# Reordering of the latent turn and the row weighting in the per-unit loops of the sample attention, on the tensor and vector engines

A Trainium2 kernel in raw Bass, reviewed for correctness before it was run.

## The reference

~~~python
import math, functools
import jax, jax.numpy as jnp
from jax import lax
import numpy as np
D_MODEL = 1024
BATCH = 1
SEQ = 512
DEPTH = 2
DEC_BATCH = 8
DEC_SEQ = 1
PAST_LEN = 4096
PAGE_SIZE = 128
N_MIXERS = 2
N_MLA_LAYERS = (DEPTH + 1) // 2
N_DIL_LAYERS = DEPTH // 2
MLA_HEADS = 16
MLA_NOPE = 64
MLA_ROPE = 32
MLA_VDIM = 64
MLA_Q_LORA = 384
MLA_KV_LORA = 256
ROPE_THETA = 10000.0
MLA_BLOCK_Q = 128
DIL_GROUPS = ((128, 1), (512, 4), (2048, 16))
DIL_HEADS = 8
DIL_HEAD_DIM = 64
D_FF = 4 * D_MODEL
EPS = 1e-6
NEG_INF = -1e30
kernel_name = "mla_dilated_swa_hybrid_step"
def rmsnorm(x, g):
    xf = x.astype(jnp.float32)
    y = xf * lax.rsqrt(jnp.mean(xf * xf, axis=-1, keepdims=True) + EPS)
    return (y * g.astype(jnp.float32)).astype(x.dtype)
def rope(x, pos):
    half = MLA_ROPE // 2
    inv = ROPE_THETA ** (-jnp.arange(half, dtype=jnp.float32) / half)
    ang = pos.astype(jnp.float32)[:, None] * inv[None, :]
    cos = jnp.cos(ang)[None, :, None, :]
    sin = jnp.sin(ang)[None, :, None, :]
    xf = x.astype(jnp.float32)
    x1, x2 = xf[..., :half], xf[..., half:]
    return jnp.concatenate([x1 * cos - x2 * sin, x1 * sin + x2 * cos], axis=-1).astype(x.dtype)
def sqrelu_ffn(h, w_up, w_down):
    return jnp.square(jax.nn.relu(h @ w_up)) @ w_down
def mla_project(x, pos, w_dq, g_q, w_uq, w_dkv, g_kv):
    B, T, _ = x.shape
    c_q = rmsnorm(x @ w_dq, g_q)
    q = (c_q @ w_uq).reshape(B, T, MLA_HEADS, MLA_NOPE + MLA_ROPE)
    q_nope = q[..., :MLA_NOPE]
    q_pe = rope(q[..., MLA_NOPE:], pos)
    kv_a = x @ w_dkv
    c_kv = rmsnorm(kv_a[..., :MLA_KV_LORA], g_kv)
    k_pe = rope(kv_a[..., None, MLA_KV_LORA:], pos)[:, :, 0]
    return q_nope, q_pe, c_kv, k_pe
def mla_prompt(x, w_dq, g_q, w_uq, w_dkv, g_kv, w_uk, w_uv, w_o):
    B, S, _ = x.shape
    pos = jnp.arange(S)
    q_nope, q_pe, c_kv, k_pe = mla_project(x, pos, w_dq, g_q, w_uq, w_dkv, g_kv)
    k_nope = jnp.einsum("bsc,chn->bshn", c_kv, w_uk)
    v = jnp.einsum("bsc,chv->bshv", c_kv, w_uv)
    nb = S // MLA_BLOCK_Q
    qn_b = jnp.moveaxis(q_nope.reshape(B, nb, MLA_BLOCK_Q, MLA_HEADS, MLA_NOPE), 1, 0)
    qp_b = jnp.moveaxis(q_pe.reshape(B, nb, MLA_BLOCK_Q, MLA_HEADS, MLA_ROPE), 1, 0)
    scale = (MLA_NOPE + MLA_ROPE) ** -0.5
    key_pos = jnp.arange(S)
    def block(args):
        qn, qp, q0 = args
        s = jnp.einsum("bqhn,bkhn->bhqk", qn, k_nope) + jnp.einsum("bqhr,bkr->bhqk", qp, k_pe)
        s = s.astype(jnp.float32) * scale
        qpos = q0 + jnp.arange(MLA_BLOCK_Q)
        s = jnp.where(key_pos[None, :] <= qpos[:, None], s, NEG_INF)
        p = jax.nn.softmax(s, axis=-1).astype(v.dtype)
        return jnp.einsum("bhqk,bkhv->bqhv", p, v)
    o = lax.map(block, (qn_b, qp_b, jnp.arange(nb) * MLA_BLOCK_Q))
    o = jnp.moveaxis(o, 0, 1).reshape(B, S, MLA_HEADS * MLA_VDIM)
    return o @ w_o, c_kv, k_pe
def mla_sample(x, ckv_pool, kpe_pool, page_table, w_dq, g_q, w_uq, w_dkv, g_kv, w_uk, w_uv, w_o):
    B, T, _ = x.shape
    past = page_table.shape[1] * PAGE_SIZE
    pos = past + jnp.arange(T)
    q_nope, q_pe, c_kv, k_pe = mla_project(x, pos, w_dq, g_q, w_uq, w_dkv, g_kv)
    ckv_past = ckv_pool[page_table].reshape(B, past, MLA_KV_LORA)
    kpe_past = kpe_pool[page_table].reshape(B, past, MLA_ROPE)
    q_lat = jnp.einsum("bthn,chn->bthc", q_nope, w_uk)
    scale = (MLA_NOPE + MLA_ROPE) ** -0.5
    s_past = jnp.einsum("bthc,bkc->bhtk", q_lat, ckv_past) + jnp.einsum("bthr,bkr->bhtk", q_pe, kpe_past)
    s_new = jnp.einsum("bthc,bkc->bhtk", q_lat, c_kv) + jnp.einsum("bthr,bkr->bhtk", q_pe, k_pe)
    causal = jnp.tril(jnp.ones((T, T), dtype=bool))
    s_new = jnp.where(causal, s_new.astype(jnp.float32), NEG_INF)
    s = jnp.concatenate([s_past.astype(jnp.float32), s_new], axis=-1) * scale
    p = jax.nn.softmax(s, axis=-1).astype(c_kv.dtype)
    o_lat = jnp.einsum("bhtk,bkc->bthc", p[..., :past], ckv_past) + jnp.einsum("bhtk,bkc->bthc", p[..., past:], c_kv)
    o = jnp.einsum("bthc,chv->bthv", o_lat, w_uv).reshape(B, T, MLA_HEADS * MLA_VDIM)
    return o @ w_o, c_kv, k_pe
def alibi_slopes():
    return jnp.power(2.0, -8.0 * jnp.arange(1, DIL_HEADS + 1, dtype=jnp.float32) / DIL_HEADS)
def _to_sub(a, d):
    B, S = a.shape[:2]
    rest = a.shape[2:]
    a = a.reshape((B, S // d, d) + rest)
    return jnp.moveaxis(a, 2, 1).reshape((B * d, S // d) + rest)
def _from_sub(a, B, d, L):
    a = a[:, :L]
    rest = a.shape[2:]
    a = jnp.moveaxis(a.reshape((B, d, L) + rest), 1, 2)
    return a.reshape((B, L * d) + rest)
def dilated_group_prompt(q, k, v, dilation, span, slopes):
    B, S, H, E = q.shape
    L = S // dilation
    nb = -(-L // span)
    pad = nb * span - L
    z = B * dilation
    qs, ks, vs = _to_sub(q, dilation), _to_sub(k, dilation), _to_sub(v, dilation)
    qb = jnp.pad(qs, ((0, 0), (0, pad), (0, 0), (0, 0))).reshape(z, nb, span, H, E)
    def band(a):
        ap = jnp.pad(a, ((0, 0), (span, pad), (0, 0), (0, 0))).reshape(z, nb + 1, span, H, E)
        return jnp.concatenate([ap[:, :-1], ap[:, 1:]], axis=2)
    kb, vb = band(ks), band(vs)
    qi = jnp.arange(span)[:, None]
    ki = jnp.arange(2 * span)[None, :]
    dist = qi + span - ki
    key_sub = (jnp.arange(nb) * span - span)[:, None, None] + ki[None]
    valid = (dist >= 0) & (dist <= span) & (key_sub >= 0)
    scale = DIL_HEAD_DIM ** -0.5
    s = jnp.einsum("znqhe,znkhe->znhqk", qb, kb).astype(jnp.float32) * scale
    s = s - slopes[:, None, None] * (dist * dilation).astype(jnp.float32)
    s = jnp.where(valid[None, :, None], s, NEG_INF)
    m = jnp.max(s, axis=-1)
    e = jnp.exp(s - m[..., None])
    den = jnp.sum(e, axis=-1)
    o = jnp.einsum("znhqk,znkhe->znqhe", e, vb.astype(jnp.float32)).reshape(z, nb * span, H, E)
    m = jnp.swapaxes(m, 2, 3).reshape(z, nb * span, H)
    den = jnp.swapaxes(den, 2, 3).reshape(z, nb * span, H)
    return _from_sub(o, B, dilation, L), _from_sub(m, B, dilation, L), _from_sub(den, B, dilation, L)
def dilated_group_sample(q, k, v, buf, window, dilation, span, slopes):
    B, T, H, E = q.shape
    WB = buf.shape[1]
    kv_all = jnp.concatenate([buf, jnp.stack([k, v], axis=2).astype(buf.dtype)], axis=1)
    idx = WB + jnp.arange(T)[:, None] - dilation * jnp.arange(span + 1)[None, :]
    valid = idx >= 0
    g = kv_all[:, jnp.maximum(idx, 0)]
    scale = DIL_HEAD_DIM ** -0.5
    s = jnp.einsum("bthe,btihe->bhti", q, g[:, :, :, 0]).astype(jnp.float32) * scale
    s = s - slopes[:, None, None] * (dilation * jnp.arange(span + 1)).astype(jnp.float32)
    s = jnp.where(valid[None, None], s, NEG_INF)
    m = jnp.max(s, axis=-1)
    e = jnp.exp(s - m[..., None])
    den = jnp.sum(e, axis=-1)
    o = jnp.einsum("bhti,btihe->bthe", e, g[:, :, :, 1].astype(jnp.float32))
    keep = min(window, WB + T)
    new_buf = kv_all[:, WB + T - keep:]
    return o, jnp.swapaxes(m, 1, 2), jnp.swapaxes(den, 1, 2), new_buf
def merge_groups(parts):
    M = functools.reduce(jnp.maximum, [m for _, m, _ in parts])
    num = sum(o * jnp.exp(m - M)[..., None] for o, m, _ in parts)
    den = sum(dn * jnp.exp(m - M) for _, m, dn in parts)
    return num / den[..., None]
def dil_prompt(x, w_qkv, w_o):
    B, S, _ = x.shape
    qkv = (x @ w_qkv).reshape(B, S, len(DIL_GROUPS), 3, DIL_HEADS, DIL_HEAD_DIM)
    slopes = alibi_slopes()
    parts, bufs = [], []
    for gi, (window, dilation) in enumerate(DIL_GROUPS):
        q, k, v = qkv[:, :, gi, 0], qkv[:, :, gi, 1], qkv[:, :, gi, 2]
        parts.append(dilated_group_prompt(q, k, v, dilation, window // dilation, slopes))
        bufs.append(jnp.stack([k, v], axis=2)[:, S - min(window, S):])
    o = merge_groups(parts).astype(x.dtype).reshape(B, S, DIL_HEADS * DIL_HEAD_DIM)
    return o @ w_o, bufs
def dil_sample(x, bufs_in, w_qkv, w_o):
    B, T, _ = x.shape
    qkv = (x @ w_qkv).reshape(B, T, len(DIL_GROUPS), 3, DIL_HEADS, DIL_HEAD_DIM)
    slopes = alibi_slopes()
    parts, bufs = [], []
    for gi, (window, dilation) in enumerate(DIL_GROUPS):
        q, k, v = qkv[:, :, gi, 0], qkv[:, :, gi, 1], qkv[:, :, gi, 2]
        o, m, dn, nbuf = dilated_group_sample(q, k, v, bufs_in[gi], window, dilation, window // dilation, slopes)
        parts.append((o, m, dn))
        bufs.append(nbuf)
    o = merge_groups(parts).astype(x.dtype).reshape(B, T, DIL_HEADS * DIL_HEAD_DIM)
    return o @ w_o, bufs
def setup_inputs(seed: int = 0) -> dict:
    key = jax.random.key(seed)
    ks = jax.random.split(key, 24)
    f32 = jnp.float32
    n_pages = PAST_LEN // PAGE_SIZE
    n_used = DEC_BATCH * n_pages
    n_pool = n_used + n_used // 4
    def nrm(k, shape, scale=1.0):
        return jax.random.normal(k, shape, f32) * scale
    def gain(k, shape):
        return 1.0 + 0.01 * jax.random.normal(k, shape, f32)
    page_table = jax.random.permutation(ks[0], n_pool)[:n_used].reshape(DEC_BATCH, n_pages).astype(jnp.int32)
    dil_states = [nrm(ks[1 + gi], (N_DIL_LAYERS, DEC_BATCH, min(w, PAST_LEN), 2, DIL_HEADS, DIL_HEAD_DIM))
                  for gi, (w, d) in enumerate(DIL_GROUPS)]
    return {
        "x_prompt": nrm(ks[4], (BATCH, SEQ, D_MODEL)),
        "x_sample": nrm(ks[5], (DEC_BATCH, DEC_SEQ, D_MODEL)),
        "cache_mla_ckv": nrm(ks[6], (N_MLA_LAYERS, n_pool, PAGE_SIZE, MLA_KV_LORA)),
        "cache_mla_kpe": nrm(ks[7], (N_MLA_LAYERS, n_pool, PAGE_SIZE, MLA_ROPE)),
        "page_table": page_table,
        "state_dil_kv_w128": dil_states[0],
        "state_dil_kv_w512": dil_states[1],
        "state_dil_kv_w2048": dil_states[2],
        "mla_w_dq": nrm(ks[8], (N_MLA_LAYERS, D_MODEL, MLA_Q_LORA), D_MODEL ** -0.5),
        "mla_g_q": gain(ks[9], (N_MLA_LAYERS, MLA_Q_LORA)),
        "mla_w_uq": nrm(ks[10], (N_MLA_LAYERS, MLA_Q_LORA, MLA_HEADS * (MLA_NOPE + MLA_ROPE)), MLA_Q_LORA ** -0.5),
        "mla_w_dkv": nrm(ks[11], (N_MLA_LAYERS, D_MODEL, MLA_KV_LORA + MLA_ROPE), D_MODEL ** -0.5),
        "mla_g_kv": gain(ks[12], (N_MLA_LAYERS, MLA_KV_LORA)),
        "mla_w_uk": nrm(ks[13], (N_MLA_LAYERS, MLA_KV_LORA, MLA_HEADS, MLA_NOPE), MLA_KV_LORA ** -0.5),
        "mla_w_uv": nrm(ks[14], (N_MLA_LAYERS, MLA_KV_LORA, MLA_HEADS, MLA_VDIM), MLA_KV_LORA ** -0.5),
        "mla_w_o": nrm(ks[15], (N_MLA_LAYERS, MLA_HEADS * MLA_VDIM, D_MODEL), (MLA_HEADS * MLA_VDIM) ** -0.5),
        "dil_w_qkv": nrm(ks[16], (N_DIL_LAYERS, D_MODEL, len(DIL_GROUPS) * 3 * DIL_HEADS * DIL_HEAD_DIM), D_MODEL ** -0.5),
        "dil_w_o": nrm(ks[17], (N_DIL_LAYERS, DIL_HEADS * DIL_HEAD_DIM, D_MODEL), (DIL_HEADS * DIL_HEAD_DIM) ** -0.5),
        "norm_mix": gain(ks[18], (DEPTH, D_MODEL)),
        "norm_ffn": gain(ks[19], (DEPTH, D_MODEL)),
        "ffn_w_up": nrm(ks[20], (DEPTH, D_MODEL, D_FF), D_MODEL ** -0.5),
        "ffn_w_down": nrm(ks[21], (DEPTH, D_FF, D_MODEL), 0.5 * D_FF ** -0.5),
        "norm_final": gain(ks[22], (D_MODEL,)),
    }
def reference(x_prompt, x_sample, cache_mla_ckv, cache_mla_kpe, page_table,
              state_dil_kv_w128, state_dil_kv_w512, state_dil_kv_w2048,
              mla_w_dq, mla_g_q, mla_w_uq, mla_w_dkv, mla_g_kv, mla_w_uk, mla_w_uv, mla_w_o,
              dil_w_qkv, dil_w_o, norm_mix, norm_ffn, ffn_w_up, ffn_w_down, norm_final):
    dil_states = (state_dil_kv_w128, state_dil_kv_w512, state_dil_kv_w2048)
    xp, xs = x_prompt, x_sample
    ckv_p, kpe_p, ckv_s, kpe_s = [], [], [], []
    dil_p = [[] for _ in DIL_GROUPS]
    dil_s = [[] for _ in DIL_GROUPS]
    for layer in range(DEPTH):
        i = layer // N_MIXERS
        hp = rmsnorm(xp, norm_mix[layer])
        hs = rmsnorm(xs, norm_mix[layer])
        if layer % N_MIXERS == 0:
            w = (mla_w_dq[i], mla_g_q[i], mla_w_uq[i], mla_w_dkv[i], mla_g_kv[i], mla_w_uk[i], mla_w_uv[i], mla_w_o[i])
            yp, c_p, k_p = mla_prompt(hp, *w)
            ys, c_s, k_s = mla_sample(hs, cache_mla_ckv[i], cache_mla_kpe[i], page_table, *w)
            ckv_p.append(c_p); kpe_p.append(k_p); ckv_s.append(c_s); kpe_s.append(k_s)
        else:
            yp, bp = dil_prompt(hp, dil_w_qkv[i], dil_w_o[i])
            ys, bs = dil_sample(hs, [st[i] for st in dil_states], dil_w_qkv[i], dil_w_o[i])
            for gi in range(len(DIL_GROUPS)):
                dil_p[gi].append(bp[gi]); dil_s[gi].append(bs[gi])
        xp = xp + yp
        xs = xs + ys
        xp = xp + sqrelu_ffn(rmsnorm(xp, norm_ffn[layer]), ffn_w_up[layer], ffn_w_down[layer])
        xs = xs + sqrelu_ffn(rmsnorm(xs, norm_ffn[layer]), ffn_w_up[layer], ffn_w_down[layer])
    y_prompt = rmsnorm(xp, norm_final)
    y_sample = rmsnorm(xs, norm_final)
    return (y_prompt, y_sample,
            jnp.stack(ckv_p), jnp.stack(kpe_p), jnp.stack(ckv_s), jnp.stack(kpe_s),
            jnp.stack(dil_p[0]), jnp.stack(dil_p[1]), jnp.stack(dil_p[2]),
            jnp.stack(dil_s[0]), jnp.stack(dil_s[1]), jnp.stack(dil_s[2]))
_drawn_inputs = setup_inputs
def setup_inputs(seed=0):
    import zlib
    import numpy as np
    out = dict(_drawn_inputs(seed))
    spreads = {}
    factors = {'cache_mla_kpe': 3.712,
     'mla_g_q': 8.0,
     'mla_g_kv': 5.857,
     'norm_mix': 5.287,
     'norm_ffn': 7.055,
     'norm_final': 5.63}
    for name, (base, spread) in spreads.items():
        noise = np.random.default_rng([zlib.crc32(name.encode()), seed]).standard_normal(out[name].shape)
        drawn = base * np.exp(spread * noise) if base else spread * noise
        out[name] = __import__('jax').numpy.asarray(drawn.astype(out[name].dtype))
    for name, factor in factors.items():
        out[name] = (out[name] * factor).astype(out[name].dtype)
    return out
~~~

## The kernel before

This version passed the check below.

Parts that the change does not touch are left out, as marked.

~~~python
from contextlib import ExitStack
import numpy as np
import concourse.bass as bass
from concourse import mybir
F32 = mybir.dt.float32
F32R = mybir.dt.float32r
I32 = mybir.dt.int32
ALU = mybir.AluOpType
ACT = mybir.ActivationFunctionType
AX = mybir.AxisListType.X
P = 128
NS = 8
NP = 512
T = NS + NP
HALF = T // 2
D = 1024
DT = D // P
FF = 4096
EPS = 1e-6
H, NOPE, ROPE, VD = 16, 64, 32, 64
QL, KVL = 384, 256
MLA_SCALE = float((NOPE + ROPE) ** -0.5)
PAST, PAGE = 4096, 128
GH, E = 8, 64
GROUPS = ((128, 1), (512, 4), (2048, 16))
DIL_SCALE = float(E ** -0.5)
KC = 8
MC = 256
WC = KC * MC
NB_T = NP // P
KPP = 8
NG = PAST // (P * KPP)
GR = 8
GW = KPP * (KVL + ROPE)
KR = 3
NU = 2 * NS
EARLY = 5
NEG = -1e30
# ... lines 39 to 59 left out
def program(nc, io):
    with ExitStack() as ctx:
        def sb(name, shape, dt=F32, at=None):
            return (at or ctx).enter_context(nc.sbuf_tensor(name, shape, dt))
# ... lines 64 to 71 left out
        KT = sb("KT", [P, KR, GW], F32, cx)
# ... lines 73 to 185 left out
        ps = ctx.enter_context(nc.psum_tensor("ps", [P, 8, 512], F32))
        LQ = 512 - P
# ... lines 188 to 194 left out
        UC = KPP * 32
# ... lines 196 to 213 left out
        FINAL = (0, 1, 2, NB_T, 3)
        FINAL_UNIT = {0: 1, 1: 2, 2: 3, NB_T: 0, 3: 1}
# ... lines 216 to 234 left out
        def semaphore(name):
            return ctx.enter_context(nc.semaphore(name))
        ident_in = semaphore("ident_in")
        tokens_in = [semaphore(f"tokens_in{t}") for t in range(NB_T)]
        samples_in = semaphore("samples_in")
        tables_in = semaphore("tables_in")
        tokens_squared = semaphore("tokens_squared")
        unused_cleared = semaphore("unused_cleared")
        diag_ready = semaphore("diag_ready")
        cq_high = semaphore("cq_high")
        cq_low = semaphore("cq_low")
        constants_in = semaphore("constants_in")
        pages_in = semaphore("pages_in")
        chunk_high = semaphore("chunk_high")
        chunk_low = semaphore("chunk_low")
        first_chunk_used = semaphore("first_chunk_used")
        tile_summed = semaphore("tile_summed")
        tile_taken = semaphore("tile_taken")
        tile_ready = semaphore("tile_ready")
        tile_high = semaphore("tile_high")
        tile_low = semaphore("tile_low")
        squares_ready = semaphore("squares_ready")
        squares_used = semaphore("squares_used")
        norm_squared = semaphore("norm_squared")
        squares_added = semaphore("squares_added")
        norm_high = semaphore("norm_high")
        norm_low = semaphore("norm_low")
        inverse_ready = semaphore("inverse_ready")
        root_ready = semaphore("root_ready")
        pages_ready = semaphore("pages_ready")
        scores_ready = semaphore("scores_ready")
        max_ready = semaphore("max_ready")
        exponents_ready = semaphore("exponents_ready")
        probs_ready = semaphore("probs_ready")
        turned_ready = semaphore("turned_ready")
        turned_taken = semaphore("turned_taken")
        output_ready = semaphore("output_ready")
        reciprocal_ready = semaphore("reciprocal_ready")
        output_taken = semaphore("output_taken")
        dil_scored = [semaphore(f"dil_scored{i}") for i in range(2)]
        dil_biased = [semaphore(f"dil_biased{i}") for i in range(2)]
        dil_max_ready = semaphore("dil_max_ready")
        dil_exp = semaphore("dil_exp")
        dil_turned = semaphore("dil_turned")
        dil_turn_taken = semaphore("dil_turn_taken")
        dil_values_used = semaphore("dil_values_used")
        dil_out_taken = semaphore("dil_out_taken")
        stats_turned = semaphore("stats_turned")
        spread_in = semaphore("spread_in")
        peak_ready = semaphore("peak_ready")
        shares_exp = semaphore("shares_exp")
        shares_ready = semaphore("shares_ready")
        shares_spread = semaphore("shares_spread")
        wuk_in = [semaphore(f"wuk_in{i}") for i in range(2)]
        queries_kept = semaphore("queries_kept")
        query_latents = semaphore("query_latents")
        queries_cleared = semaphore("queries_cleared")
        wuv_in = semaphore("wuv_in")
        query_copied = semaphore("query_copied")
        new_products = semaphore("new_products")
        new_scores_taken = semaphore("new_scores_taken")
        queries_spread = semaphore("queries_spread")
        first_half_high = semaphore("first_half_high")
        keys_turned = semaphore("keys_turned")
        unit_scored = semaphore("unit_scored")
        unit_max_ready = semaphore("unit_max_ready")
        max_spread = semaphore("max_spread")
        bias_ready = semaphore("bias_ready")
        keys_exp = semaphore("keys_exp")
        probs_turned = semaphore("probs_turned")
        probs_placed = semaphore("probs_placed")
        low_ready = semaphore("low_ready")
        unit_weights = semaphore("unit_weights")
        group_summed = semaphore("group_summed")
        rows_ready = semaphore("rows_ready")
        key_den_ready = semaphore("key_den_ready")
        weights_ready = semaphore("weights_ready")
        latent_copied = semaphore("latent_copied")
        latent_ready = semaphore("latent_ready")
        latent_taken = semaphore("latent_taken")
        products_ready = semaphore("products_ready")
        keys_used = semaphore("keys_used")
        keys_summed = semaphore("keys_summed")
        sample_max_ready = semaphore("sample_max_ready")
        sample_max_known = semaphore("sample_max_known")
        sample_exp = semaphore("sample_exp")
        sample_summed = semaphore("sample_summed")
        pads_cleared = semaphore("pads_cleared")
        final_ready = semaphore("final_ready")
        token_sums_ready = semaphore("token_sums_ready")
        token_sums_taken = semaphore("token_sums_taken")
        token_root_ready = semaphore("token_root_ready")
        rows_turned = semaphore("rows_turned")
        rows_copied_dve = semaphore("rows_copied_dve")
        rows_copied_act = semaphore("rows_copied_act")
        dve_step = semaphore("dve_step")
        latents_stored = semaphore("latents_stored")
        rows_stored = semaphore("rows_stored")
        states_copied = semaphore("states_copied")
        chunk_in = [semaphore(f"chunk_in{i}") for i in range(2)]
        nat_stored = [semaphore(f"nat_stored{i}") for i in range(2)]
        gather_in = [semaphore(f"gather_in{i}") for i in range(GR)]
        keyS_in = [semaphore(f"keyS_in{i}") for i in range(4)]
        valS_in = [semaphore(f"valS_in{i}") for i in range(8)]
        queries_in = [semaphore(f"queries_in{i}") for i in range(2)]
# ... lines 340 to 343 left out
        NI = H // 2 * NB_T
# ... lines 345 to 352 left out
        TURN = {item: i for i, item in enumerate(turn_order())}
# ... lines 354 to 362 left out
        NAT_ROWS = sum(3 + len(kept_tiles(gi)) for gi in range(3))
        NATS = [(NAT_ROWS + 1) // 2, NAT_ROWS // 2]
        ST_V = sum(len(kept_tiles(gi)) for gi in range(3))
        QKV = [(gi, part_) for part_ in range(3) for gi in range(3)]
        KEY_TILES = [8 + 5 * gi + j // 2 for gi in range(3) for j in range(NS)]
        NEW_SCORES, MAX_TURN, MAX_SPREAD, SUM_SPREAD, VALUES = 24, 25, 26, 28, 28
# ... lines 369 to 398 left out
        KINDS = [full, rotary, full, narrow, full] + [pair] * (H // 2)
        PIECES = {narrow: 1, full: 1, rotary: 1, pair: 2}
        DU = GH
        FIRST = (1, 2, 3, 0)
# ... lines 403 to 408 left out
        def _(pe):
# ... lines 410 to 455 left out
            def late_linear(sample_split, a, us, hi, lo):
                if a:
                    pe.wait_ge(tile_low, sample_split - 1)
                    pe.wait_ge(keys_exp, NU)
                    pe.wait_ge(latent_taken, NS - 1)
                else:
# ... lines 462 to 650 left out
                    pe.wait_ge(output_taken, p)
                for b in range(NB_T):
                    for a in range(2):
                        h = 2 * p + a
                        ins = pe.matmul(ps[a * VD:(a + 1) * VD, 5, b * P:], v[:, b, h * VD:(h + 1) * VD], turned(a, b, 1, slice(b * P, NP)),
                                        start=(b == 0), stop=(b == NB_T - 1), skip_group_check=True)
                ins.then_inc(output_ready, 1)
            pe.wait_ge(tile_taken, vw.at("tile_summed"))
            for step in range(3):
                project(step)
                warm(2 if step < 2 else 1, 4)
            for n in range(NI + 3):
                p, t = n // NB_T, n % NB_T
                if t == 0 and n < NI:
                    pe.wait_ge(tile_taken, vw.at("tile_summed"))
                if n < NI:
                    scores(n)
                if n == 0:
                    latent_queries(0)
                if n == NI + 2:
                    pe.wait_ge(tile_taken, vw.at("tile_summed"))
                if n == NI + 2:
                    warm(2, 0)
                if t == 2 and p:
                    values(p - 1)
                    spread_den(p - 1)
                if 2 <= n < NI + 2 and t != 2:
                    turn(n - 2, 0)
                if t < 3 and n < NI - NB_T:
                    project(t)
                    if t == 2 and p == H // 2 - 2:
                        mark["projected"] = vw.at("tile_summed")
                if 2 <= n < NI + 2 and t == 2:
                    turn_first(n - 2)
                if t == 3 and n < NI - NB_T:
                    pe.wait_ge(tile_taken, vw.at("tile_summed"))
                    latent_queries(p + 1)
                if n == NI - 1:
                    new_scores()
                if 2 <= n < NI + 2 and t != 2:
                    turn(n - 2, 1)
            pe.wait_ge(tile_taken, vw.at("tile_summed"))
            def unit_scores(u):
                b, k = u // 2, u % 2
                if k == 0:
                    pe.wait_ge(queries_spread, 2 * (b + 1))
                if u >= 2:
                    pe.wait_ge(keys_exp, u - 1)
                pe.wait_ge(keys_turned, 2 * u + 2)
                for j in range(9):
                    for g in range(2):
                        n = 2 * u + g
                        kt = keys_at(n)[:, 0:KPP * KVL].rearrange("p (s j q) -> p s j q", s=KPP, j=8)
                        moving = kt[:, :, j, :] if j < 8 else keys_at(n)[:, KPP * KVL:]
                        ins = pe.matmul(ps[64 * g:64 * g + 64, k, 0:UC], qbd[b % 2][:, j, :, :].rearrange("p q h -> p (q h)"), moving,
                                        start=(j == 0), stop=(j == 8), skip_group_check=True)
                ins.then_inc(unit_scored, 1)
            def spread_max(u):
                pe.wait_ge(unit_max_ready, u + 1)
                pe.matmul(ps[:, 2 + u % 2, 0:P // H], heads[:], max_rows[:, u % 2, :], start=True, stop=True,
                          skip_group_check=True).then_inc(max_spread, 1)
            def unit_values(u):
                b, k = u // 2, u % 2
                pe.wait_ge(probs_placed, u + 1)
                if u == 0:
                    pe.wait_ge(output_taken, H // 2)
                if b >= 2:
                    pe.wait_ge(latent_copied, b - 1)
                for c in range(2 * KPP):
                    r = 32 * (c % 4)
                    n = 2 * u + c // KPP
                    ins = pe.matmul(ps[r:r + 32, 4 + b % 2, k * KVL:(k + 1) * KVL], pfin[u % 2][:, c * 32:(c + 1) * 32],
                                    gat[:, n % GR, (c % KPP) * KVL:(c % KPP + 1) * KVL], start=(c < 4), stop=(c >= 2 * KPP - 4),
                                    skip_group_check=True)
                    if c % KPP == KPP - 1:
                        ins.then_inc(group_summed, 1)
            def sum_rows(b):
                pe.wait_ge(rows_ready, b + 1)
                for k in range(2):
                    ins = pe.matmul(ps[:, 2 + b % 2, 2 * P:2 * P + 1], heads[:], rowsw[:, b, k:k + 1], start=(k == 0), stop=(k == 1),
                                    skip_group_check=True)
                ins.then_inc(key_den_ready, 1)
            def turn_latent(b):
                pe.wait_ge(weights_ready, b + 1)
                pe.wait_ge(latent_copied, b + 1)
                for c in range(2):
                    for k in range(2):
                        pe.matmul(ps[:, 6 + (b + 1) % 2, c * H:(c + 1) * H], latent[:, k * KVL + c * P:k * KVL + (c + 1) * P], pick[:, k, :],
                                  start=(k == 0), stop=(k == 1), skip_group_check=True)
                pe.matmul(ps[:, 6 + (b + 1) % 2, 2 * H:3 * H], ones[0:H, :], dnew[:], start=True, stop=True,
                          skip_group_check=True).then_inc(latent_ready, 1)
            for u in range(NU + 2):
                if u < NU:
                    unit_scores(u)
                    spread_max(u)
                if u == 0:
                    warm(2, 1)
                if 1 <= u <= NU:
                    unit_values(u - 1)
                if u >= 3 and u % 2:
                    turn_latent((u - 3) // 2)
                if u >= 2 and u % 2 == 0:
                    sum_rows((u - 2) // 2)
                if u == NU:
                    late_units = [(vw.at("tile_summed") + 1 + mt) % 4 for mt in range(2)]
                    late_parts = wparts(w_begin(), 0, KC, MC)
                    sample_split = vw.tick("a", DT + 1)
                    late_linear(sample_split, 1, late_units, *late_parts)
            pe.wait_ge(wuv_in, 16)
            pe.wait_ge(latent_taken, NS)
            u = z_begin()
            for h in range(H):
                r = (h % 2) * VD
                for k in range(2):
                    ins = pe.matmul(ps[r:r + VD, 2 * u, (h // 2) * NS:(h // 2 + 1) * NS], wuv[:, k, h * VD:(h + 1) * VD],
                                    olat[:, k, h, :], start=(k == 0), stop=(k == 1), skip_group_check=True)
            z_end(ins)
            late_linear(sample_split, 0, late_units, *late_parts)
            for c in range(3):
                linear(KC, 2, MC, hA_k)
            def mlp():
                first_linear(h_ffn, EARLY)
                linear(KC, 2, MC, h_ffn)
                for hf in range(2):
                    loop(pe, vw, 4 if hf else 3, {"w": 2, "tile_summed": 4},
                         lambda i: [linear(KC, 2, MC, h_ffn) for _ in range(2)])
                    uppers = vw.tick("a", 16)
                    pe.wait_ge(tile_low, uppers - KC)
                    def down(i):
                        for m in range(2):
                            us = None
                            for kk in range(2):
                                slot = w_begin()
                                hi, lo = wparts(slot, 0, KC, MC)
                                if kk == 0:
                                    pe.wait_ge(tile_taken, vw.at("tile_summed", 2))
                                    us = [(vw.n["tile_summed"] + mt) % 4 for mt in range(2)]
                                else:
                                    pe.wait_ge(tile_low, uppers)
                                for mt in range(2):
                                    c = slice(mt * P, (mt + 1) * P)
                                    ins = whole(us[mt], lambda k: hi[:, k, c], lambda k: lo[:, k, c],
                                                lambda k, hl: uT[:, kk * KC + k, hl, :], range(KC),
                                                start=(kk == 0), stop=(kk == 1))
                                    if kk == 1 and mt == 0:
                                        ins.then_inc(tile_summed, 1)
                                ins.then_inc(tile_summed if kk else first_chunk_used, 1)
                            vw.tick("tile_summed", 2)
                    loop(pe, vw, 2, {"w": 4, "tile_summed": 4}, down)
            mlp()
            def to_rows(src, n, gi):
                u = z_begin()
                for f in range(4):
                    ins = pe.transpose(ps[0:n, 2 * u, f * P:(f + 1) * P], src(f), ident[:])
                z_end(ins)
                mark.setdefault("rows", []).append(vw.at("tile_summed"))
            mark["ffn0"] = vw.at("tile_summed")
            def sample_step(tile):
                if tile == NEW_SCORES:
                    pe.wait_ge(products_ready, 1)
                    u = z_begin()
                    for hp in range(2):
                        ins = pe.matmul(ps[:, 2 * u, hp * 96:(hp + 1) * 96], half[:, hp, :],
                                        prodS[:].rearrange("p g t b -> p (g t b)"), start=(hp == 0), stop=True,
                                        skip_group_check=True)
                    z_end(ins)
                if tile == MAX_TURN:
                    pe.wait_ge(sample_max_ready, 1)
                    u = z_begin()
                    z_end(pe.transpose(ps[0:64, 2 * u, 0:P], mS[:, 0, :], ident[:]))
                if tile == MAX_SPREAD:
                    pe.wait_ge(sample_max_known, 1)
                    u = z_begin()
                    z_end(pe.matmul(ps[:, 2 * u, 0:64], ones[0:64, :], mS[0:64, 1, :], start=True, stop=True))
                if tile == SUM_SPREAD:
                    pe.wait_ge(sample_summed, 1)
                    u = z_begin()
                    z_end(pe.matmul(ps[:, 2 * u, 0:64], ones[:], mS[:, 3, :], start=True, stop=True))
                q, after = divmod(tile - VALUES, 2)
                if 0 <= q < NS // 2 and not after:
                    if q == 0:
                        pe.wait_ge(sample_exp, 1)
                    u = z_begin()
                    for i, gi in ((0, 0), (0, 1), (1, 0), (1, 1), (0, 2), (1, 2)):
                        n = 3 * (2 * q + i) + gi
                        pe.wait_ge(valS_in[n % 8], 16 * (n // 8 + 1))
                        ins = pe.matmul(ps[strip(i, gi), 2 * u, :], sE[:, gi, 2 * q + i, :], valS[n % 8], start=(gi < 2), stop=(gi > 0),
                                        skip_group_check=True)
                    z_end(ins)
                    mark.setdefault("values", []).append(vw.at("tile_summed"))
                if 0 <= q < NS // 2 and after:
                    pe.wait_ge(tile_taken, mark["values"][q])
                    u = z_begin()
                    for f in range(4):
                        ins = pe.matmul(ps[:, 2 * u, 2 * f:2 * f + 2], owned[q][:, f * P:(f + 1) * P], half[:, :, 0],
# ... lines 846 to 1163 left out
        def _(dve):
# ... lines 1165 to 1308 left out
                link(dve.tensor_tensor(new_all, ps[:, 5, 0:P].rearrange("p (h b) -> p b h", h=H),
                                       heads[:, 0:H].rearrange("p (o h) -> p o h", o=1).to_broadcast([P, NS, H]), ALU.mult))
                link(dve.tensor_reduce(newT[:], new_all, AX, ALU.add))
                free(dve.tensor_scalar(nb3[:, :, 2], newT[:], -MLA_SCALE, None, ALU.mult))
            def turn_group(n):
                if n >= KR + 2:
                    dve.wait_ge(unit_scored, (n - KR) // 2 + 1)
                dve.wait_ge(gather_in[n % GR], 32 * (n // GR + 1))
                dve.transpose(keys_at(n), gat[:, n % GR, :]).then_inc(keys_turned, 1)
            for step in range(3):
                projected(0, step)
            for n in range(NI + 3):
                p, t = n // NB_T, n % NB_T
                if n < NI:
                    dve.wait_ge(scores_ready, n + 1)
                    s_ = slice(2 * (n % 2), 2 * (n % 2) + 2)
                    d = ps[:, s_, t * P:(t + 1) * P]
                    link(dve.tensor_tensor(d, d, causal[:].rearrange("p (o k) -> p o k", o=1).to_broadcast([P, 2, P]), ALU.add))
                    link(dve.tensor_reduce(mxs[:, s_], ps[:, s_, 0:(t + 1) * P], AX, ALU.max))
                    dve.tensor_scalar(nbs[:, s_], mxs[:, s_], -MLA_SCALE, None, ALU.mult).then_inc(max_ready, 1)
                if t == 1 and p:
                    dve.wait_ge(probs_ready, 2 * NB_T * p)
                    dve.reciprocal(rdens[:], dens[:, (p - 1) % 2, :]).then_inc(reciprocal_ready, 1)
                if t == 2 and p:
                    dve.wait_ge(output_ready, p)
                    if n >= NI:
                        dve.memset(qbd1[:], 0.0).then_inc(queries_cleared, 1)
                    dve.wait_ge(turned_taken, TURN["share", p - 1, 0] + 1)
                    s_ = slot_begin()
                    dve.tensor_tensor(tmp[:, s_, NS:], ps[:, 5, :], shareP[:], ALU.mult).then_inc(output_taken, 1)
                if t < 3 and n < NI - NB_T:
                    projected(p + 1, t)
                if n == NI - 3:
                    new_products_out()
                if NI - 2 <= n < NI + 2:
                    copy_queries(n - (NI - 2))
                if n == NI:
                    new_bias()
                if n == NI + 1:
                    dve.memset(qbd0[:], 0.0).then_inc(queries_cleared, 1)
                    turn_group(0)
                    turn_group(1)
            dve.wait_ge(tile_low, vw.at("a") - 1)
            def row_max(u):
                dve.wait_ge(unit_scored, u + 1)
                link(dve.tensor_reduce(unit_max[:], ps[:, u % 2, 0:UC], AX, ALU.max))
                dve.tensor_scalar(max_rows[:, u % 2, :], row_mask[:], unit_max[:, 0:1], -MLA_SCALE, ALU.mult,
                                  ALU.mult).then_inc(unit_max_ready, 1)
            def over_rows(u):
                dve.wait_ge(max_spread, u + 1)
                dve.tensor_reduce(nb3[:, u // 2, u % 2:u % 2 + 1], ps[:, 2 + u % 2, 0:P // H], AX, ALU.min).then_inc(bias_ready, 1)
            def turn_probs(u):
                dve.wait_ge(keys_exp, u + 1)
                if u >= 2:
                    dve.wait_ge(probs_placed, u - 1)
                dve.transpose(pturn[u % 2], pexp[u % 2]).then_inc(probs_turned, 1)
            def lowest(b):
                dve.scalar_tensor_tensor(out=low[:, b:b + 1], in0=nb3[:, b, 0:1], scalar=nb3[:, b, 1:2], in1=nb3[:, b, 2:3],
                                         op0=ALU.min, op1=ALU.min).then_inc(low_ready, 1)
            def weigh_rows(b):
                dve.wait_ge(unit_weights, b + 1)
                dve.tensor_tensor(rowsw[:, b, :], rows[:, b, :], wts[:, b, 0:2], ALU.mult).then_inc(rows_ready, 1)
            def weights(b):
                dve.wait_ge(key_den_ready, b + 1)
                link(dve.tensor_tensor(den1[:], ps[:, 2 + b % 2, 2 * P:2 * P + 1], wts[:, b, 2:3], ALU.add))
                link(dve.reciprocal(rdn[:], den1[:]))
                link(dve.tensor_scalar(wr[:], wts[:, b, :], rdn[:, 0:1], None, ALU.mult))
                for k in range(2):
                    dve.tensor_scalar(pick[:, k, :], heads[:, 0:H], wr[:, k:k + 1], None, ALU.mult)
                dve.tensor_scalar(dnew[:], heads[0:H, 0:H], wr[0:H, 2:3], None, ALU.mult).then_inc(weights_ready, 1)
            def latent_out(b):
                dve.wait_ge(latent_ready, b + 1)
                link(dve.tensor_copy(pnb[:], ps[:, 6 + (b + 1) % 2, 2 * H:3 * H]))
                for k in range(2):
                    ins = dve.scalar_tensor_tensor(out=olat[:, k, :, b], in0=pnb[:], scalar=ckvT[:, k, b:b + 1],
                                                   in1=ps[:, 6 + (b + 1) % 2, k * H:(k + 1) * H], op0=ALU.mult, op1=ALU.add)
                ins.then_inc(latent_taken, 1)
            for u in range(NU + 3):
                if u == 1:
                    dve.wait_ge(tile_low, vw.at("a"))
                    for i in range(2):
                        dve.memset(pfin[i], 0.0)
                if u < NU - 1:
                    turn_group(2 * u + 2)
                if 1 <= u <= NU:
                    turn_probs(u - 1)
                if u >= 2 and u % 2 == 0 and u <= NU:
                    lowest((u - 2) // 2)
                if u >= 4 and u % 2 == 0:
                    latent_out((u - 4) // 2)
                if u >= 3 and u % 2:
                    weights((u - 3) // 2)
                if u < NU:
                    row_max(u)
                if u < NU - 1:
                    turn_group(2 * u + 3)
                if u < NU:
                    over_rows(u)
                if u >= 2 and u % 2 == 0 and u <= NU:
                    weigh_rows((u - 2) // 2)
            u = z_take()
            vw.tick("a")
            free(dve.tensor_copy(oS[:], ps[:, 2 * u, 0:DT * NS].rearrange("p (f b) -> p f b", f=DT)))
            def residual(f, u=None):
                u = z_take(u)
                free(dve.tensor_tensor(cols(xT, f), cols(xT, f), zt(u), ALU.add))
            for f in range(DT):
                residual(f)
                if f == 7:
                    norm_lo(5, DT, h_ffn)
                    norm_lo(6, DT, h_ffn)
                add_square(f)
                if f not in (5, 6):
                    norm_lo(f, DT, h_ffn)
            def mlp(last=False):
                rsqrt(D)
                for hf in range(2):
                    def up(i):
                        for j in range(4):
                            u = z_take()
                            s_ = slot_begin()
                            out = cols(tmp, s_)
                            free(dve.scalar_tensor_tensor(out=out, in0=zt(u), scalar=0.0, in1=rooted(u), op0=ALU.max, op1=ALU.mult))
                            dve.wait_ge(tile_taken, vw.at("tile_summed"))
                            dve.tensor_tensor(tmp[:, s_, :], tmp[:, s_, :], tmp[:, s_, :], ALU.mult).then_inc(tile_ready, 1)
                    loop(dve, vw, 4, {"tile_summed": 4, "a": 4}, up)
                    if hf == 0:
                        loop(dve, vw, 2, {"tile_summed": 4}, lambda i: [residual(i * 4 + j) for j in range(4)])
                    else:
                        for f in range(DT):
                            residual(f)
                            add_square(f)
                            if not last:
                                norm_lo(f, 2 * DT, h_mix)
            mlp()
            dve.memset(sE[:], 0.0).then_inc(pads_cleared, 1)
            rsqrt(D)
            nn = 0
            def row_tile(n, out):
                u = z_take()
                free(dve.tensor_copy(out, ps[0:n, 2 * u, :]))
            dve.wait_ge(tile_low, vw.at("a"))
            bh = lambda t: t.rearrange("p (b h) -> p b h", b=NS)
            new = lambda g: sN[:, g, :, :].rearrange("p h b -> p b h")
            def score_sample(n):
                gi, b = n // NS, n % NS
                i = n // 4
                if n % 4 == 0:
                    dve.wait_ge(queries_in[i % 2], 16 * (i // 2 + 1))
                dve.wait_ge(keyS_in[n % 4], 16 * (n // 4 + 1))
                if n >= 2:
                    dve.wait_ge(keys_summed, n - 1)
                dve.tensor_tensor(prodKS[n % 2], keyS[n % 4], queryS[i % 2][:, b % 4, :], ALU.mult).then_inc(keys_used, 1)
                dve.wait_ge(keys_used, n + 1)
                dve.tensor_reduce(sS[:, gi, b, :], prodKS[n % 2].rearrange("p (h e) -> p h e", h=GH), AX,
                                  ALU.add).then_inc(keys_summed, 1)
            def sample_step(tile):
                for n, t in enumerate(KEY_TILES):
                    if t == tile:
                        score_sample(n)
                if tile == NEW_SCORES:
                    u = z_take()
                    for hp in range(2):
                        ins = dve.tensor_copy(sN[:, :, hp::2, :], ps[:, 2 * u, hp * 96:(hp + 1) * 96].rearrange(
                            "p (g t b) -> p g t b", g=3, t=4))
                    free(ins)
                    dve.wait_ge(keys_summed, 3 * NS)
                    for g in range(3):
                        ins = dve.tensor_tensor(sS[:, g, :, :], sS[:, g, :, :],
                                                sdist[:, g * GH:(g + 1) * GH].rearrange("p (o h) -> p o h", o=1).to_broadcast([P, NS, GH]),
                                                ALU.add)
                    link(ins)
                    dve.wait_ge(tile_taken, vw.at("tile_summed"))
                    m0 = bh(mS[:, 0, :])
                    link(dve.tensor_tensor(m0, sS[:, 0, :, :], sS[:, 1, :, :], ALU.max))
                    link(dve.tensor_tensor(m0, m0, sS[:, 2, :, :], ALU.max))
                    link(dve.tensor_tensor(m0, m0, new(0), ALU.max))
                    link(dve.tensor_tensor(m0, m0, new(1), ALU.max))
                    dve.tensor_tensor(m0, m0, new(2), ALU.max).then_inc(sample_max_ready, 1)
                if tile == MAX_TURN:
                    u = z_take()
                    free(dve.tensor_reduce(mxs[0:64, 0:1], ps[0:64, 2 * u, 0:P], AX, ALU.max))
                    dve.wait_ge(tile_taken, vw.at("tile_summed"))
                    dve.tensor_scalar(mS[0:64, 1, :], ident[0:64, 0:64], mxs[0:64, 0:1], None, ALU.mult).then_inc(sample_max_known, 1)
                if tile == MAX_SPREAD:
                    u = z_take()
                    free(dve.tensor_copy(mS[:, 2, :], ps[:, 2 * u, 0:64]))
                    dve.wait_ge(tile_taken, vw.at("tile_summed"))
                    for g in range(3):
                        dve.tensor_tensor(sS[:, g, :, :], sS[:, g, :, :], bh(mS[:, 2, :]), ALU.subtract)
                        ins = dve.tensor_tensor(new(g), new(g), bh(mS[:, 2, :]), ALU.subtract)
                    ins.then_inc(exponents_ready, 1)
                if tile == SUM_SPREAD - 1:
                    dve.wait_ge(sample_exp, 1)
# ... lines 1503 to 1663 left out
        def _(act):
# ... lines 1665 to 1853 left out
            for part_ in range(2):
                spread_queries(1, part_)
            for u in range(NU + 1):
                if u >= 2 and u % 2 == 0:
                    latent_copy((u - 2) // 2)
                if u == NU - 1:
                    act.wait_ge(unit_scored, NU)
                    slot_ = vw.n["w"] % 2
                    vw.tick(f"chunk_in{slot_}")
                    act.wait_ge(chunk_in[slot_], 16 * vw.at(f"chunk_in{slot_}"))
                    act.activation(whl[:, slot_, 0, 0:WC // 2], wraw[:, slot_, 0:WC // 2], ACT.Copy).then_inc(first_half_high, 1)
                if u < NU:
                    unit_exp(u)
                if u == NU - 1:
                    act.activation(whl[:, slot_, 0, WC // 2:], wraw[:, slot_, WC // 2:], ACT.Copy).then_inc(chunk_high, 1)
                    vw.tick("w")
                if u and u < NU - 3:
                    spread_queries((u - 1) // 2 + 2, (u - 1) % 2)
                if u < NU:
                    place_probs(u)
                    if u % 2:
# ... lines 1875 to 2102 left out
def kernel(**inputs):
# ... lines 2104 to 2129 left out
    for name, x in arrays.items():
        x = np.ascontiguousarray(x)
        feed[f"in_{name}"] = x
        io[name] = nc.dram_tensor(f"in_{name}", x.shape, mybir.dt.from_np(x.dtype), kind="ExternalInput").ap()
    for name, shape in outs.items():
        io[name] = nc.dram_tensor(f"out_{name}", shape, F32, kind="ExternalOutput").ap()
    io["q_scr"] = nc.dram_tensor("q_scratch", (6, 4 * GH * E), F32, kind="Internal").ap()
# ... lines 2137 to 2149 left out
~~~

## The change

The sample-attention pipeline runs 16 units, two per sample, with scores, maxima, exponents and value sums spread over PE, DVE and ACT. The change issues `turn_latent` on PE right after `unit_scores`, ahead of `spread_max` and `unit_values`. On DVE it issues `weigh_rows` right after `row_max`, ahead of the second key transpose and `over_rows`. The aim is to make the denominators and the turned latents available sooner, so that neither waits behind work that does not feed it.

~~~diff
--- before.py
+++ after.py
@@ -741,15 +741,16 @@
                           skip_group_check=True).then_inc(latent_ready, 1)
             for u in range(NU + 2):
                 if u < NU:
                     unit_scores(u)
+                if u >= 3 and u % 2:
+                    turn_latent((u - 3) // 2)
+                if u < NU:
                     spread_max(u)
                 if u == 0:
                     warm(2, 1)
                 if 1 <= u <= NU:
                     unit_values(u - 1)
-                if u >= 3 and u % 2:
-                    turn_latent((u - 3) // 2)
                 if u >= 2 and u % 2 == 0:
                     sum_rows((u - 2) // 2)
                 if u == NU:
                     late_units = [(vw.at("tile_summed") + 1 + mt) % 4 for mt in range(2)]
@@ -1399,14 +1400,14 @@
                 if u >= 3 and u % 2:
                     weights((u - 3) // 2)
                 if u < NU:
                     row_max(u)
+                if u >= 2 and u % 2 == 0 and u <= NU:
+                    weigh_rows((u - 2) // 2)
                 if u < NU - 1:
                     turn_group(2 * u + 3)
                 if u < NU:
                     over_rows(u)
-                if u >= 2 and u % 2 == 0 and u <= NU:
-                    weigh_rows((u - 2) // 2)
             u = z_take()
             vw.tick("a")
             free(dve.tensor_copy(oS[:], ps[:, 2 * u, 0:DT * NS].rearrange("p (f b) -> p f b", f=DT)))
             def residual(f, u=None):
~~~

## The check

The check is the build for the chip, then a run in the instruction-level simulator with its race detector on. The run must end, and the outputs must be finite and agree with the reference within bounds. The ways it can end:

A. it passes
B. a data race: two accesses to the same memory (SBUF, PSUM or DRAM) that nothing orders, a PSUM bank conflict among them
C. a semaphore race: a wait that different increments can meet, or an increment or clear that is not ordered with a wait and can change what the wait sees
D. deadlock or hang: instructions wait on each other for ever, whether the build finds the cycle, the simulator stops, or the run times out
E. NaN or inf turns up in an output or on the way
F. wrong values: finite, but they differ from the reference by more than the check allows
G. a read of memory that was never written or still holds another tile's data, or an access out of bounds
H. the build refuses the kernel: no space, an operand or instruction that the hardware rules do not allow, or a check of the builder such as low-precision accumulation
I. the chip stops the program with an error

## The review, before the run

Write b for the sample. `weigh_rows(b)` and `sum_rows(b)` run at u = 2b+2. `weights(b)` and `turn_latent(b)` run at u = 2b+3.

**Deadlock, PE side.** `turn_latent(b)` waits for `weights_ready` b+1 and `latent_copied` b+1.
- DVE issues `weights(b)` before `row_max(2b+3)`, so it does not need the delayed `spread_max(2b+3)`. It needs `key_den_ready` b+1, from PE at u = 2b+2.
- The `turn_probs(2b+2)` ahead of it needs `unit_exp(2b+2)`. That needs `over_rows(2b+2)` and `spread_max(2b+2)`, both one trip earlier.
- `latent_copy(b)` is at the top of ACT's trip 2b+2 and uses value sums PE issued at u = 2b+2.

No cycle.

**Deadlock, DVE side.** `weigh_rows(b)` now precedes `over_rows(2b+2)`, so `unit_weights` b+1 must not come after ACT's `unit_exp(2b+2)`. The producer is not shown. The last sample's weights can only come at ACT trip 15, so the `if u % 2:` branch after `place_probs(u)` fits, at trip 2b+1. That needs `turn_probs(2b+1)` and `lowest(b)`, both earlier in DVE's trip 2b+2. No cycle.

**Counts.** No increment or wait is added or removed, and each semaphore touched keeps one producing engine. Nothing for C.

**SBUF reuse.**
- `rowsw`, `wts`, `rows` and `nb3` are indexed by b.
- `pick` and `dnew` are rewritten by `weights(b+1)`, after `latent_out(b)` has waited for `latent_ready` b+1.
- `turn_latent` still waits for the copy before it reads the single `latent` buffer.

**PSUM banks 6 and 7.** `turn_latent(b)` writes bank `6 + (b + 1) % 2`. Its earlier reader, `latent_out(b-2)`, precedes `weights(b)` on DVE, so `weights_ready` orders the two. `latent_out(b-1)` reads the other bank. Safe.

**PSUM banks 0, 1, 4 and 5.** The guards for scores and value sums (`keys_exp`, `latent_copied`) are untouched.

**PSUM banks 2 and 3.** This place deserves the least trust. Three things share the pair:
- `spread_max(u)` writes `ps[:, 2 + u % 2, 0:P // H]`.
- `over_rows(u)` reads the same slice on DVE.
- `sum_rows(b)` writes `ps[:, 2 + b % 2, 2 * P:2 * P + 1]`, later read by `weights(b)`.

At u = 2b+2, `over_rows(u)` always reads bank 2. For even b, `sum_rows(b)` also writes bank 2, on all 128 partitions.

Formerly `weigh_rows(b)` followed `over_rows(2b+2)` on DVE. The wait `pe.wait_ge(rows_ready, b + 1)` therefore also proved that the read of bank 2 had finished. Now `rows_ready` fires before the read, with `turn_group(2u+3)` still between them.

A replacement order is missing. Of PE's other waits before `sum_rows(b)`, the ones that reach furthest are `unit_max_ready` 2b+3, from `row_max`, and `probs_placed` 2b+2, from ACT's trip 2b+1. Both precede `over_rows(2b+2)`. In the other direction, `over_rows` waits only for `max_spread`, which PE raises before `sum_rows`.

With b = 0, u = 2: PE runs `spread_max(2)`, `unit_values(1)`, `sum_rows(0)` into bank 2. DVE runs `row_max(2)`, `weigh_rows(0)`, `turn_group(7)`, `over_rows(2)` out of bank 2. Nothing orders the last two. The same holds at b = 2, 4 and 6. Odd b writes bank 3 and is clear.

The columns differ (256 against 0 to 7), so no value is overwritten. The Trainium skill's PSUM page makes the hazard one of bank and 32-partition quadrant: a TensorE write and a VectorE read there collide even at disjoint columns. In this phase the code otherwise alternates by bank, even for tiny outputs. A detector that works at byte level, or only on overlap in simulated time, might stay silent, since the 16 value matmuls may outlast the transpose.

**Spread against weights.** `spread_max(2b+3)` waits for `unit_max_ready` 2b+4, which follows `weights(b)` on DVE. Ordered.

**Numerics, shapes, dtypes.** Operands and formulas are unchanged. `start=True` in `sum_rows` clears only written-bits, and no accumulation is open in bank 2.

Chances: A 0.28, B 0.62, C 0.01, D 0.05, E 0.01, F 0.01, G 0.01, H 0.005, I 0.005.

Forecast: B.

## The result

The version failed with a data race.

~~~text
PsumBankConflict: PSUM bank conflict (core 0): PE WRITE(ps) and the earlier DVE READ(ps) both use PSUM bank 2, partitions 0-31, and nothing orders them: the earlier instruction is DVE instruction #316 and engine PE is only synchronized with DVE instructions through #314. Two engines may not access one 2048-byte PSUM bank within the same 32-partition quadrant at the same time, reads included and whether or not their bytes overlap (here partitions 0-127 on DVE and 0-127 on PE): the bank is one single-ported RAM per partition and the hardware does not arbitrate. On trn2 the NEFF runs to completion and NRT reports TRAINIUM_NC_ERROR_TYPE_PSUM_COLLISION (NRT_EXEC_COMPLETED_WITH_ERR, code 1004), a colliding read can return corrupted data and a colliding Activation or DVE write is mostly dropped; measured for every pairing of a PE write, an Activation read or write and a DVE read or write in one block, clean across quadrants and across banks. Order the two with a semaphore wait, or put them on different banks. (neuron-cc's scheduler fences such pairs, in a pass concourse does not run; Tile serializes the accesses to each PSUM bank.)
Prior Instruction I-9503 : DVE TensorReduce wait:S[max_spread]>=3 out=[dt.float32@nb3_set+3:[[24, 128], [1, 1]]] in=[dt.float32@ps_set+1024:[[4096, 128], [1, 8]]] op=AluOpType.min axis=AxisListType.X  update:S[bias_ready]++1
Current Instruction I-1638 :  PE Matmult wait:S[rows_ready]>=1 out=[dt.float32@ps_set+1280:[[4096, 128], [1, 1]]] in=[dt.float32@rowsw_set:[[16, 128], [1, 1]], dt.float32@heads_set:[[128, 128], [1, 128]]] start_tensor_calc=True stop_tensor_calc=False tile_size=(128, 128) tile_position=(0, 0) 
~~~

## The repair

A later version passed the same check. Against the failing version:

~~~diff
--- before.py
+++ after.py
@@ -721,19 +721,19 @@
                     n = 2 * u + c // KPP
                     ins = pe.matmul(ps[r:r + 32, 4 + b % 2, k * KVL:(k + 1) * KVL], pfin[u % 2][:, c * 32:(c + 1) * 32],
                                     gat[:, n % GR, (c % KPP) * KVL:(c % KPP + 1) * KVL], start=(c < 4), stop=(c >= 2 * KPP - 4),
                                     skip_group_check=True)
                     if c % KPP == KPP - 1:
                         ins.then_inc(group_summed, 1)
             def sum_rows(b):
                 pe.wait_ge(rows_ready, b + 1)
                 for k in range(2):
-                    ins = pe.matmul(ps[:, 2 + b % 2, 2 * P:2 * P + 1], heads[:], rowsw[:, b, k:k + 1], start=(k == 0), stop=(k == 1),
+                    ins = pe.matmul(ps[:, 3, 2 * P:2 * P + 1], heads[:], rowsw[:, b, k:k + 1], start=(k == 0), stop=(k == 1),
                                     skip_group_check=True)
                 ins.then_inc(key_den_ready, 1)
             def turn_latent(b):
                 pe.wait_ge(weights_ready, b + 1)
                 pe.wait_ge(latent_copied, b + 1)
                 for c in range(2):
                     for k in range(2):
                         pe.matmul(ps[:, 6 + (b + 1) % 2, c * H:(c + 1) * H], latent[:, k * KVL + c * P:k * KVL + (c + 1) * P], pick[:, k, :],
                                   start=(k == 0), stop=(k == 1), skip_group_check=True)
@@ -1365,19 +1365,19 @@
                 dve.transpose(pturn[u % 2], pexp[u % 2]).then_inc(probs_turned, 1)
             def lowest(b):
                 dve.scalar_tensor_tensor(out=low[:, b:b + 1], in0=nb3[:, b, 0:1], scalar=nb3[:, b, 1:2], in1=nb3[:, b, 2:3],
                                          op0=ALU.min, op1=ALU.min).then_inc(low_ready, 1)
             def weigh_rows(b):
                 dve.wait_ge(unit_weights, b + 1)
                 dve.tensor_tensor(rowsw[:, b, :], rows[:, b, :], wts[:, b, 0:2], ALU.mult).then_inc(rows_ready, 1)
             def weights(b):
                 dve.wait_ge(key_den_ready, b + 1)
-                link(dve.tensor_tensor(den1[:], ps[:, 2 + b % 2, 2 * P:2 * P + 1], wts[:, b, 2:3], ALU.add))
+                link(dve.tensor_tensor(den1[:], ps[:, 3, 2 * P:2 * P + 1], wts[:, b, 2:3], ALU.add))
                 link(dve.reciprocal(rdn[:], den1[:]))
                 link(dve.tensor_scalar(wr[:], wts[:, b, :], rdn[:, 0:1], None, ALU.mult))
                 for k in range(2):
                     dve.tensor_scalar(pick[:, k, :], heads[:, 0:H], wr[:, k:k + 1], None, ALU.mult)
                 dve.tensor_scalar(dnew[:], heads[0:H, 0:H], wr[0:H, 2:3], None, ALU.mult).then_inc(weights_ready, 1)
             def latent_out(b):
                 dve.wait_ge(latent_ready, b + 1)
                 link(dve.tensor_copy(pnb[:], ps[:, 6 + (b + 1) % 2, 2 * H:3 * H]))
                 for k in range(2):
~~~

## Which parts matter

Each of these was run through the same check:

- only the part of the repair at lines 730 to 730 (from `ins = pe.matmul(ps[:, 2 + b % 2, 2 * P:2 * P + 1], heads[:], rowsw[:, `) of the failing version: produced NaN or inf ("NonfiniteError: rdn has 23 nonfinite elements, 17.96875%")
- only the part of the repair at lines 1374 to 1374 (from `link(dve.tensor_tensor(den1[:], ps[:, 2 + b % 2, 2 * P:2 * P + 1], wts`) of the failing version: failed with a data race, as before

## Why

**The fault.** The change moves `weigh_rows((u - 2) // 2)` on DVE from after `over_rows(u)` to before `turn_group(2 * u + 3)` and `over_rows(u)`. No operand changes, but an ordering that PE relied on disappears.

The message fixes the trip:
- The DVE reduce waits for `S[max_spread]>=3`. In `over_rows(u)` the wait is `u + 1`, so u = 2.
- It reads `ps_set+1024`. A partition row has 8 × 512 fp32, so 1024 = 2 × 512 is bank 2, column 0. That matches `2 + u % 2`.
- The PE matmul waits for `S[rows_ready]>=1`, so it is `sum_rows(0)`, which PE also issues at u = 2. It has start set and stop clear, so it is the k = 0 matmul.
- It writes `ps_set+1280` = 1024 + 256. That is bank 2, column `2 * P`, matching `2 + b % 2` for b = 0.

Before the change, DVE ran `over_rows(2)` and then `weigh_rows(0)`. PE's `pe.wait_ge(rows_ready, b + 1)` therefore also covered the read of bank 2.

In the failing version DVE runs `row_max(2)`, `weigh_rows(0)`, `turn_group(7)`, `over_rows(2)`. `rows_ready` now stands for an instruction ahead of the read. The message says so: PE is synchronized through #314, and the read is #316. The gap fits one transpose in between, though the numbering of waits is not shown.

No other wait on PE fills the gap. `unit_max_ready` at 3 comes from `row_max(2)`, and `probs_placed` at 2 precedes `over_rows(2)`. In the other direction, `max_spread` is raised before PE reaches `sum_rows(0)`.

For b up to 6, `sum_rows(b)` and `over_rows(2b + 2)` share a trip, and that read is in bank 2; for b = 7 there is no such read. By the code, b = 0, 2, 4 and 6 are therefore unordered, and odd b, in bank 3, is not. The report shows only b = 0.

**The repair.** Line 730 moves the PE write of `sum_rows` to bank 3 for every b. Line 1374 moves the DVE read in `weights` to the same place.

- Line 1374 alone: the race remains, because PE still writes bank 2 for even b.
- Line 730 alone: the run ends in `NonfiniteError: rdn`. For even b, `weights` still reads column 256 of bank 2, where `sum_rows` no longer writes. `rdn` is the reciprocal of `den1`, which is built from that read.

Line 730 is the part that removes the conflict, and line 1374 keeps the reader with the writer. Both are needed.

This is a cure and does not merely silence the check. Among `sum_rows`, `weights`, `spread_max` and `over_rows`, bank 3's order follows from the code:
- `over_rows(2b + 1)` and `weights(b - 1)`, the earlier readers, are in DVE trip 2b + 1. `weigh_rows(b)` is in trip 2b + 2, so `rows_ready` covers both.
- For b up to 6, the next `spread_max` into bank 3 is at u = 2b + 3. It waits for `unit_max_ready` at 2b + 4, which `row_max(2b + 3)` raises after `weights(b)` has read. For b = 7 no `spread_max` follows, and that sample used bank 3 before the repair too.
- `over_rows(2b + 2)` reads bank 2, which `sum_rows` now leaves alone.

The move of `turn_latent` on PE has nothing to do with the fault. The repaired version keeps it, along with the early `weigh_rows`, and passes.

Putting only `weigh_rows` back behind `over_rows` should also restore the order, but that combination was not run.

**Not settled.** The evidence does not show what column 256 of bank 2 held in the run of line 730 alone, why 23 of 128 elements were non-finite, or which b that was.

## On a chip

Yes, if the two accesses overlap in time: the Trainium skill's PSUM page reports that a TensorE write and a VectorE read in one bank and quadrant raise `PSUM_COLLISION` (status 1004) even at disjoint columns, and that colliding reads mostly get wrong data, less of it for smaller footprints; here that could change the softmax bias `nb3`. The code leaves the order open, but the read is only 8 columns wide and nothing shown says how often the two would meet on a chip.

## The review in hindsight

The review named the fault and chose B. The deciding step was to ask what `rows_ready` had proved before the change: "Now `rows_ready` fires before the read, with `turn_group(2u+3)` still between them." It then went through PE's other waits and found no replacement, and checked the other direction through `max_spread`. Working with b = 0, u = 2 gave exactly the pair in the report, including columns 256 and 0 to 7 of bank 2.

The weak point is the hedge that "A detector that works at byte level, or only on overlap in simulated time, might stay silent", which left 0.28 on a pass. The tool's message states a rule by bank and quadrant "whether or not their bytes overlap". It bases the report on missing synchronization, with the DVE read already listed as the earlier instruction. The PSUM page named in the review already gave the bank-and-quadrant rule for the chip.

Its findings of no deadlock are borne out, since the repaired version keeps both moves and passes. That includes the early wait on `unit_weights`, whose producer lies in a part left out.

## What to carry to other kernels

When an instruction that raises a semaphore moves ahead of others on its engine, list everything the old position proved finished, and check that each waiter still has an order against the instructions left behind. For PSUM do this by bank and 32-partition quadrant, so that small results parked in another buffer's bank count as sharing it. When moving such a result to another bank, move its writer and its reader together (the run with only the writer moved ended in non-finite values), and check both against the new bank's other users.
